# A change to a kernel

A Trainium2 kernel in raw Bass. Each change is traced through the code before it is run; then its result is given, and at the end why.

## The inputs

From the reference program:

~~~python
D_MODEL = 1024
BATCH = 1
SEQ = 1024
DEPTH = 2
DEC_BATCH = 8
DEC_SEQ = 1
PAST_LEN = 4096
PAGE_SIZE = 128
HEAD_DIM = 64
A_WIDTH = D_MODEL // 2
CONV_W = 3
B_HEADS = (D_MODEL // 2) // HEAD_DIM
B_KV_HEADS = 2
SWA_WINDOW = 128
C_WIDTH = D_MODEL // 2
POOL_WINDOWS = (2, 4, 8, 16)
POOL_GROUPS = len(POOL_WINDOWS)
POOL_GC = C_WIDTH // POOL_GROUPS
POOL_PAD = max(POOL_WINDOWS) - 1
D_HEADS = (D_MODEL // 2) // HEAD_DIM
DIL_PATTERNS = ((128, 1), (512, 4), (2048, 16))
DIL_MAX_WINDOW = max(w for w, _ in DIL_PATTERNS)
MEM_LEN = 256
CA_HEADS = 4
CA_HEAD_DIM = D_MODEL // CA_HEADS
FFN_HIDDEN = -(-8 * D_MODEL // (3 * 256)) * 256
N_EVEN = (DEPTH + 1) // 2
N_ODD = DEPTH // 2
EVEN_IN = 3 * A_WIDTH + (B_HEADS + 2 * B_KV_HEADS) * HEAD_DIM
EVEN_SPLITS = (A_WIDTH, 2 * A_WIDTH, 3 * A_WIDTH, 3 * A_WIDTH + B_HEADS * HEAD_DIM,
               3 * A_WIDTH + (B_HEADS + B_KV_HEADS) * HEAD_DIM)
EVEN_MIX = A_WIDTH + B_HEADS * HEAD_DIM
RMS_EPS = 1e-6
~~~

The reference program's inputs, by name, type and shape:

~~~text
x_prompt: float32 [1, 1024, 1024]
x_sample: float32 [8, 1, 1024]
mem_prompt: float32 [1, 256, 1024]
cache_conv: float32 [1, 8, 2, 512]
cache_swa_k: float32 [1, 8, 128, 2, 64]
cache_swa_v: float32 [1, 8, 128, 2, 64]
state_pool: float32 [1, 8, 15, 512]
cache_dil_k: float32 [1, 8, 2048, 8, 64]
cache_dil_v: float32 [1, 8, 2048, 8, 64]
cache_mem_k: float32 [2, 8, 256, 4, 256]
cache_mem_v: float32 [2, 8, 256, 4, 256]
norm_mix: float32 [2, 1024]
norm_ca: float32 [2, 1024]
norm_mem: float32 [2, 1024]
norm_ffn: float32 [2, 1024]
norm_final: float32 [1024]
w_in_even: float32 [1, 1024, 2304]
conv_w: float32 [1, 3, 512]
sinks: float32 [1, 8]
w_out_even: float32 [1, 1024, 1024]
w_in_odd: float32 [1, 1024, 2048]
pool_w: float32 [1, 4, 128, 128]
pool_scale: float32 [1, 512]
w_out_odd: float32 [1, 1024, 1024]
w_ca_q: float32 [2, 1024, 1024]
w_ca_kv: float32 [2, 1024, 2048]
w_ca_o: float32 [2, 1024, 1024]
w_ffn_in: float32 [2, 1024, 5632]
w_ffn_out: float32 [2, 2816, 1024]
~~~

## The kernel

This version passes the check below. Parts that the changes do not touch are left out, as marked.

~~~python
from contextlib import ExitStack
import numpy as np
import concourse.bass as bass
from concourse import mybir
F32 = mybir.dt.float32
F32R = mybir.dt.float32r
ALU = mybir.AluOpType
ACT = mybir.ActivationFunctionType
AX_X = mybir.AxisListType.X
P = 128
D = 1024
SEQ = 1024
BATCH_S = 8
TOK = SEQ + BATCH_S
CH = D // P
# ... lines 16 to 22 left out
HEAD = 64
PAIRS = 4
# ... lines 25 to 38 left out
PIECES = [(qb, 4 * part, min(4, qb + 1 - 4 * part), part == 0, 4 * part + 4 > qb)
# ... lines 40 to 42 left out
HALVES = [2 if piece[2] > 2 else 1 for piece in PIECES] + [1]
def halves_until(k):
    return sum(HALVES[:len(PIECES) if k == "sample" else k])
def blocks_of(k, half):
    return range(2 * half, min(2 * half + 2, PIECES[k][2]))
def place_in_half(h, b):
    return 512 * (b // 2) + 256 * h + P * (b % 2)
# ... lines 50 to 61 stand in the diff
            4: [("S", 4), ("T", 2), ("V", 1)],
            5: [("S", 5), ("T", 3), ("V", 2)],
            6: [("S", 6), ("T", 4), ("V", 3)],
            7: [("S", 7), ("T", 5), ("V", 4)],
            8: [("S", "sample"), ("T", 6), ("V", 5)],
            9: [("S", 8), ("T", 7), ("V", 6)],
            10: [("S", 9), ("V", 7)],
            11: [("S", 10), ("T", 8)],
            12: [("S", 11), ("T", 9), ("V", 8)]}
Q_AHEAD = (1, 2, 3)
DIL_DRAIN = {0: [("T", 10), ("V", 9)], 1: [("T", 11), ("V", 10)], 2: [("V", 11), ("T", "sample")], 3: [("V", "sample")],
# ... lines 73 to 182 left out
    for i, (name, turns, units, events) in enumerate(out):
# ... lines 184 to 191 left out
PHASES = phases()
# ... lines 193 to 195 left out
def at(event, phase, turn=0, k=0):
    base = CREDIT.get(event, 0)
    for name, turns, _, events in PHASES:
        per = events.get(event, 0)
        if name == phase:
            return turn * per + (base + k)
        base += turns * per
    raise KeyError(phase)
SOONER = [(t, q) for t in range(3) for q in range(3)]
# ... lines 205 to 219 left out
    bank = plan[p][0]
    before = [j for j in range(p - 1, -1, -1) if plan[j][0] == bank]
# ... lines 222 to 229 left out
def pairs_ahead(phase, turn=0):
    units = {name: n for name, _, n, _ in PHASES}
# ... lines 232 to 289 left out
def program(nc, dram):
    ctx = ExitStack()
    with ctx:
# ... lines 293 to 302 left out
        h_hi = place("h_hi", [P, CH, TOK], F32R)
        h_lo = place("h_lo", [P, CH, TOK], F32R)
# ... lines 305 to 330 left out
        (mix0, q0, k0, v0, vnat0, vnew0, qd0, ps0, smask0, drawn0, mask0, ks0, vs0, conv_u, cgate, conv_t, stash,
         cur, sink8, rs2) = over(
# ... lines 333 to 337 left out
            ("stash", [P, PAIRS, STASH], F32), ("cur", [P, STASH], F32), ("sink8", [P, 3], F32),
# ... lines 339 to 342 left out
        (mix1, p1_third, k1, v1, vnat1, vnew1, qd1, p1_ring, pt1, ps1, smask1, drawn1, mask1, kv_slot1, peak1, den1,
         binv1) = over(
            ("mix1", [P, CH, TOK], F32), ("p1_third", [P, TOK], F32), ("k1", [P, TOK], F32), ("v1", [P, TOK], F32),
            ("vnat1", [P, QB, P], F32), ("vnew1", [BATCH_S, P], F32), ("qd1", [P, BATCH_S, 32], F32),
            ("p1_ring", [P, 2, 1024], F32), ("pt1", [P, 1024], F32), ("ps1", [P, 385], F32), ("smask1", [P, 385], F32), ("drawn1", [P, 256], F32),
            ("mask1", [P, 1024], F32), ("kv_slot1", [P, BATCH_S * 384], F32), ("peak1", [P, 8], F32), ("den1", [P, 8], F32),
# ... lines 349 to 354 stand in the diff
            ("pool_b", [P, POOL_PAD + SEQ], F32), ("pool_d", [P, 2, TOK], F32), ("pool_s", [P, 2, BATCH_S], F32))
        g_hi, g_lo, mem_hi, mem_lo, ptc, qdc = over(
# ... lines 357 to 413 left out
        ps_t = ctx.enter_context(nc.psum_tensor("ps_turned", [P, 1024], F32))
# ... lines 415 to 425 left out
        sem = {n: ctx.enter_context(nc.semaphore(n)) for n in names}
# ... lines 427 to 432 left out
        stored = {n: ctx.enter_context(nc.semaphore(f"stored_{n}")) for n in ("k", "v", "u", "y", "past", "hid")}
        y_landed = [[ctx.enter_context(nc.semaphore(f"landed_y{n}_{name}")) for name in PRODUCTS] for n in range(2)]
        hid_landed = ctx.enter_context(nc.semaphore("landed_hid"))
        block = ctx.enter_context(nc.Block())
# ... lines 437 to 445 left out
        def _(sp):
            sp.dma_start(gains[:], dram["gains"]).then_inc(loads["gains"], 16)
            def unit_in(n, s, buf):
                sp.dma_start(buf, dram["w"][bass.ds(n, 1)].rearrange("a p n -> p (a n)")).then_inc(landed[s], 16)
# ... lines 450 to 470 left out
            for t, (a, b) in enumerate(TILES):
                for half in range(2):
                    sp.wait_ge(sem["answered"], at("answered", "norm_final", 0, 2 * t + half + 1))
                    c = slice(4 * half, 4 * half + 4)
                    sp.dma_start(dram["y"][:, c, a:b], answer[:, c, a:b]).then_inc(stored["y"], 16)
            sp.wait_ge(stored["past"], 32)
        @block.gpsimd
        def _(pool):
# ... lines 479 to 482 left out
            pool.sem_inc(stored["u"], 16)
            pool.sem_inc(stored["hid"], 16)
# ... lines 485 to 508 left out
            def pair(l, ph, i, m, second=w_raw[:, 1, :]):
# ... lines 510 to 517 left out
                def split(b):
                    if ph.startswith("ffnpre"):
                        place_, n = FIRST_SLOT[b], FIRST_ORDER.index(b)
                        if n < 2:
                            pool.wait_ge(sem["unit_started"], at("unit_started", ph, i))
                            pool.sem_inc(gate_sem["pool"], 1)
                            high(slot(w_hi, place_), block_of[b])
                            pool.wait_ge(sem["hi_split"], at("hi_split", ph, i, n + 1))
                        else:
                            pool.wait_ge(sem["hi_cast"], at("hi_cast", ph, i, FIRST_CASTS.index(b) + 1))
                            pool.sem_inc(gate_sem["pool"], 1)
                        low(slot(w_lo, place_), block_of[b], slot(w_hi, place_), "block_split")
                        return
                    else:
                        pool.wait_ge(sem["hi_cast"], at("hi_cast", ph, i, 7 * m + b + 1))
                        pool.sem_inc(gate_sem["pool"], 1)
                    low(slot(w_lo, b), block_of[b], slot(w_hi, b), "block_split")
                for s in range(2):
                    pool.wait_ge(landed[s], 16 * pairs_ahead(ph, i) + (16 * m + 16))
                if ph.startswith("ffnpre"):
                    pool.wait_ge(stored["k"], stored_before(l, 1, CA_HEADS))
# ... lines 539 to 600 left out
        def _(pe):
# ... lines 602 to 611 left out
                pe.wait_ge(sem["freed_dve"], at("freed_dve", phase))
# ... lines 613 to 628 left out
            def begin(phase, t, chunks, hi, lo, slot, u=0):
# ... lines 630 to 632 left out
                if chunks[0] == 0:
                    pe.wait_ge(sem["half_split"], at("half_split", phase, 0, u + 1))
                    if u == 0:
                        pe.wait_ge(sem["freed_dve"], bank_wait(phase, 0, t)[1])
                    else:
                        pe.wait_ge(sem["peaked"], at("peaked", f"att1_{PAIRS - 1}", 0, len(PIECES) + 1))
# ... lines 639 to 664 left out
            def turn_values(phase, turn, k, v, n, new):
                pe.wait_ge(sem[n[0]], n[1])
                pe.wait_ge(sem["mixed_out"], at("mixed_out", *new))
                for b in range(QB):
                    pe.transpose(ps_t[:, P * b:P * b + P], v[:, P * b:P * b + P], ident[:])
                pe.transpose(ps_o[0:BATCH_S, 0:P], v[:, SEQ:TOK], ident[:]).then_inc(sem["v_turned"], 1)
            def attention_step(phase, turn, kind, q, k, vnat, vnew, qd, p, pt, ps, ks, vs, drawn, emptied, part=0, slots=None, turn_v=None):
# ... lines 672 to 674 left out
                def step(what, job):
                    s, t = jobs_before + order_s(kind, job), jobs_before + order_t(job, n)
                    if what == "S":
# ... lines 678 to 703 left out
                        else:
                            kb, nb = key_blocks(kind, job)
# ... lines 706 to 715 left out
                    elif what == "T":
                        if job == 0:
                            if kind == "swa":
                                pe.wait_ge(sem["v_ready"], at("v_ready", "kv0", 0, 1))
                            pe.wait_ge(sem["mixed_out"], at("mixed_out", phase, turn, jobs_before))
# ... lines 721 to 733 left out
                        mm.then_inc(sem["turned"], 1)
# ... lines 735 to 740 left out
                    else:
                        if kind == "mem" and job == 0:
                            pe.wait_ge(sem["v_ready"], at("v_ready", phase, turn, part + 1))
                        pe.wait_ge(sem["turned_in"], at("turned_in", phase, turn, t + 1))
                        if job == n - 1:
                            pe.wait_ge(sem["drawn"], at("drawn", phase, turn, part + 1))
                        pe.wait_ge(sem["mixed_out"], at("mixed_out", phase, turn, jobs_before + min(t - jobs_before, n - 1)))
# ... lines 748 to 770 left out
                        else:
                            kb, nb = key_blocks(kind, job)
# ... lines 773 to 814 left out
            def cross(l):
# ... lines 816 to 822 left out
                last = None
                for h in range(CA_HEADS):
# ... lines 825 to 837 left out
                    pe.wait_ge(sem["freed_dve"], at("freed_dve", ph, 0, 7))
# ... lines 839 to 843 left out
                    pe.wait_ge(sem["freed_dve"], at("freed_dve", ph, 0, 9))
                    pe.wait_ge(sem["mixed_out"], at("mixed_out", ph))
# ... lines 846 to 849 left out
                    mm.then_inc(sem["v_turned"], 1)
# ... lines 851 to 863 left out
                            pe.wait_ge(sem["freed_dve"], bank_wait(ph, 0, 9)[1])
# ... lines 865 to 885 left out
                    last = step
# ... lines 887 to 894 left out
                            pe.wait_ge(sem["freed_dve"], done - 2)
                        elif b == 2:
                            pe.wait_ge(sem["freed_dve"], done - 1 + t)
# ... lines 898 to 900 left out
                            pe.wait_ge(sem["freed_dve"], done + 2 * FIRST_READS.index({3: 1, 6: 0, 5: 3}[b]) + t + 1)
# ... lines 902 to 933 left out
                    pe.wait_ge(sem["freed_dve"], at("freed_dve", f"ffnpre{l}", 0, 2 * FIRST_READS.index(0) + 1))
# ... lines 935 to 939 left out
                    pe.wait_ge(sem["freed_dve"], at("freed_dve", f"ffnpre{l}", 0, 2 * read_ + 2))
# ... lines 941 to 957 left out
                                pe.wait_ge(sem["freed_dve"], at("freed_dve", ph, i, back[bank]))
                            else:
                                pe.wait_ge(sem["freed_dve"], bank_wait(ph, i, p)[1])
# ... lines 961 to 979 left out
                            pe.wait_ge(sem["freed_dve"], at("freed_dve", ph, g, before))
# ... lines 981 to 998 left out
                        pe.wait_ge(sem["freed_dve"], at("freed_dve", ph, 0, (-3, -3, -2)[p]))
                    else:
                        pe.wait_ge(sem["freed_dve"], bank_wait(ph, 0, p)[1])
# ... lines 1002 to 1070 left out
            with pe.Fori(0, PAIRS) as i:
                step = attention_step("att0", i, "swa", q0, k0, vnat0, vnew0, qd0, p0, pt0, ps0, ks0, vs0, drawn0,
                                      [("v_ready", at("v_ready", "kv0", 0, 1))])
                def woven(position):
                    if position == 1:
                        pe.wait_ge(sem["freed_dve"], at("freed_dve", "att0", i, 3))
                    for what, job in WOVEN.get(position, ()):
                        step(what, job)
# ... lines 1079 to 1102 left out
            for g in range(4):
                p = unit("pool1", 0, g, p, TILES, h_hi, h_lo, chunk_ready("into_mix1") if g == 0 else None,
                         after=lambda t: behind(g, t))
            unit("att1pre", 0, 0, 0, TILES, h_hi, h_lo, slot=first_slot("att1pre"))
            pool_map(3)
            def dilated(i):
# ... lines 1109 to 1111 left out
                def score(k):
                    pe.wait_ge(sem["peaked"], at("peaked", ph, 0, SCORE_ORDER.index(k)))
                    if k == "sample":
                        pe.wait_ge(sem["q_spread"], at("q_spread", ph, 0, 1))
# ... lines 1116 to 1137 stand in the diff
                        for b in range(3):
                            pe.transpose(ps_t[:, P * b:P * b + P], ps1[:, P * b:P * b + P], ident[:])
                        pe.transpose(ps_t[0:BATCH_S, 384:512], sel["dil"][:], ident[:]).then_inc(sem["turned"], 1)
                        return
                    for half in range(HALVES[k]):
                        pe.wait_ge(sem["turned_in"], at("turned_in", ph, 0, done + half - 1 if k and HALVES[k - 1] > 1 else done))
# ... lines 1144 to 1147 left out
                        mm.then_inc(sem["turned"], 1)
                def mix(k):
                    done = halves_until(k)
                    if k == "sample":
                        pe.wait_ge(sem["turned_in"], at("turned_in", ph, 0, done + 1))
# ... lines 1153 to 1157 left out
                        todo += [(to(b), pt1[0:BATCH_S, row(3, b):row(3, b) + 32], vnew1[:, :]) for b in range(BATCH_S)]
                        for j, (o, w, a) in enumerate(todo):
                            mm = pe.matmul(o, w, a, start=(j < 4), stop=(j >= len(todo) - 4), skip_group_check=True)
# ... lines 1161 to 1166 stand in the diff
                        pe.wait_ge(sem["turned_in"], at("turned_in", ph, 0, done + half + 1))
                        for m in blocks_of(k, half):
                            for h in range(2):
                                r, at_ = HEAD * h, place_in_half(h, m)
                                mm = pe.matmul(ps_o[r:r + HEAD, 0:P], vnat1[:, kb + m, r:r + HEAD], pt1[:, at_:at_ + P],
                                               start=(opens and m == 0), stop=(closes and m == nb - 1), skip_group_check=True)
                        mm.then_inc(sem["mixed"], 1)
                    if closes:
                        pe.wait_ge(sem["inverted"], at("inverted", ph, 0, BIAS_ORDER.index(k) + 1))
                        c = 2 * (qb % 2)
                        for h in range(2):
                            r = HEAD * h
                            mm = pe.matmul(ps_o[r:r + HEAD, P:2 * P], inv1[:, c + h:c + h + 1].to_broadcast([P, HEAD]), ident[:],
                                           start=True, stop=True, skip_group_check=True)
                        mm.then_inc(sem["spread"], 1)
                def step(what, k):
                    past_waits()
                    if what == "S":
                        score(k)
                    elif what == "T":
                        turn(k)
                    elif what == "V":
                        mix(k)
                    else:
                        pe.wait_ge(sem["drawn"], at("drawn", ph, 0, 1))
                        for b in range(2):
                            mm = pe.transpose(ps_t[:, P * b:P * b + P], drawn1[:, P * b:P * b + P], ident[:])
                        mm.then_inc(sem["redrawn"], 1)
                return step
            last = None
            for i in range(PAIRS):
                ph, slot = f"att1_{i}", first_slot(f"att1_{i}")
                step = dilated(i)
                def drain(position):
                    for what, k in DIL_DRAIN.get(position, ()) if last else ():
                        last(what, k)
                def key(position):
                    if position == 1 and i == 0:
# ... lines 1205 to 1219 stand in the diff
                drain(0)
                if i not in Q_AHEAD:
                    unit(ph, 0, 0, 0, TILES, h_hi, h_lo, slot=slot, pause=lambda t: drain(2 * t + 1),
                         after=lambda t: drain(2 * t + 2))
                p = unit(ph, 0, 1, 3, TILES, h_hi, h_lo, slot=1 - slot, pause=lambda t: key(2 * t + 1),
                         after=lambda t: key(2 * t + 2))
                if i < PAIRS - 1:
# ... lines 1227 to 1234 stand in the diff
                         after=lambda t: fill(2 * t + 8))
# ... lines 1236 to 1243 stand in the diff
            ca_out(1)
            ffn(1)
        @block.scalar
        def _(act):
# ... lines 1248 to 1272 left out
                    act.wait_ge(sem["freed_dve"], at("freed_dve", phase, i, p + 1))
                    follow(phase, i, p, bass.ds(2 * i + p // 3, 1), *TILES[p % 3])
            def high_piece(mix, hi, t, q):
                c, (a, b) = slice(2 * q, 2 * q + 2), TILES[t]
                copy(hi[:, c, a:b], mix[:, c, a:b]).then_inc(sem["hi_ready"], 1)
            def split(phase, mix, hi, pieces):
                act.wait_ge(sem["mixed_out"], at("mixed_out", phase))
                act.wait_ge(sem["freed_dve"], at("freed_dve", phase))
                act.wait_ge(sem["tile_done"], at("tile_done", phase))
                for piece in pieces:
                    high_piece(mix, hi, *piece)
                act.wait_ge(sem["lo_ready"], at("lo_ready", phase, 0, 12))
            def values_in(vnat, vnew, phase, turn, k):
                act.wait_ge(sem["v_turned"], at("v_turned", phase, turn, k + 1))
                copy(vnat[:, :, :], ps_t[:, 0:1024].rearrange("p (b d) -> p b d", b=QB))
                copy(vnew[:, :], ps_o[0:BATCH_S, 0:P]).then_inc(sem["v_ready"], 1)
            def attention(phase, turn, kind, mix, chunk, p, pt, ps, drawn, part=0, values=None, store=None, ahead={}, redrawn=True):
# ... lines 1290 to 1294 left out
                for g, group in enumerate(groups(kind, emptying=True)):
                    if store and g == len(JOBS[kind]):
                        store()
                    for what, job in group:
# ... lines 1299 to 1307 left out
                                act.wait_ge(sem["turned"], at("turned", phase, turn, before + job - 1))
# ... lines 1309 to 1328 left out
                        elif what == "T":
                            act.wait_ge(sem["turned"], at("turned", phase, turn, t + 1))
# ... lines 1331 to 1336 left out
                            mm.then_inc(sem["turned_in"], 1)
                        elif what == "R":
# ... lines 1339 to 1350 left out
                            mm.then_inc(sem["mixed_out"], 1)
# ... lines 1352 to 1355 left out
                        else:
# ... lines 1357 to 1366 left out
                            mm.then_inc(sem["mixed_out"], 1)
            def cross(l):
                def redraw(h):
# ... lines 1370 to 1375 left out
                    mm.then_inc(sem["mixed_out"], 1)
                for h in range(CA_HEADS):
                    ph = f"cross{l}_{h}"
                    act.wait_ge(sem["tile_done"], at("tile_done", ph, 0, 1))
                    act.dma_start(kv_slotc[:, :], dram["mem_cache_k"][l, h]).then_inc(loads["k_slot"], 16)
                    if h:
                        redraw(h - 1)
                    act.wait_ge(sem["freed_dve"], at("freed_dve", ph, 0, 4))
                    act.dma_start(dram["mem_k"][l, h].rearrange("p c n -> p (c n)"), kc[:, :, :].rearrange("p c n -> p (c n)")).then_inc(stored["k"], 16)
                    def values_turned():
                        act.wait_ge(sem["freed_dve"], at("freed_dve", ph, 0, 9))
                        act.dma_start(dram["mem_v"][l, h].rearrange("p c n -> p (c n)"), mixc[:, 2 * h + 1, 512:1024]
                                      ).then_inc(stored["v"], 16)
                        act.wait_ge(sem["v_turned"], at("v_turned", ph, 0, 1))
                        copy(vnatc[:, :, :], ps_t[:, 512:1024].rearrange("p (m d) -> p m d", m=2)).then_inc(sem["v_ready"], 1)
                    def values_stored():
                        act.wait_ge(stored["v"], stored_before(l, 1, h + 1))
# ... lines 1393 to 1412 left out
                    act.wait_ge(sem["freed_dve"], at("freed_dve", f"caout{l}", i, p + 1))
# ... lines 1414 to 1474 left out
            def ffn(l):
# ... lines 1476 to 1481 left out
                            act.wait_ge(sem["freed_dve"], at("freed_dve", ph, i, p + 6))
# ... lines 1483 to 1485 left out
                def store(ph, i, step, event, buf, to, n):
                    act.wait_ge(sem[event], at(event, ph, i, n))
                    past_waits()
                    act.dma_start(to[bass.ds(step, 1)].rearrange("a p s n -> p (a s n)"), buf).then_inc(stored["hid"], 16)
# ... lines 1490 to 1542 left out
                def cast(b, ph, i, m, raw, later=0):
# ... lines 1544 to 1549 left out
                    block = block_of[b]
                    if b in (3, 5) and m == (ph == f"ffndown{l}"):
                        block = w_more[:, 0:512] if b == 3 else w_more[:, 512:1024]
                    copy(w_hi[:, b % 4 // 2, 512 * (b % 2):512 * (b % 2) + 512], block).then_inc(sem["hi_cast"], 1)
# ... lines 1554 to 1581 left out
                act.wait_ge(stored["hid"], 16 + HID_STORES * l + HID_STORES - 16)
# ... lines 1583 to 1601 left out
                    act.wait_ge(sem["freed_dve"], at("freed_dve", ph, 0, CH * t + n + 1))
                def square_of(t, n):
                    act.activation(sq_all[:, n, slice(*TILES[t])], x[:, n, slice(*TILES[t])], ACT.Square).then_inc(sem["squared"], 1)
                if l == 0:
                    for dst, name in ((pool_hist, "pool_hist"), (pool_w, "pool_w"), (pool_rcp, "pool_rcp"), (pool_gain, "pool_gain")):
                        act.dma_start(dst[:], dram[name]).then_inc(loads["pool1"], 16)
# ... lines 1608 to 1647 left out
            for half in range(2):
                c = slice(4 * half, 4 * half + 4)
                act.dma_start(x[:, c, 0:TILE], dram["x"][:, c, 0:TILE]).then_inc(loads[f"x0{half}"], 16)
            act.dma_start(x[:, :, TILE:TILE * 2], dram["x"][:, :, TILE:TILE * 2]).then_inc(loads["x1"], 16)
# ... lines 1652 to 1654 left out
            def high_parts(t):
                a, b = TILES[t]
                for n in range(CH):
# ... lines 1658 to 1661 left out
                    copy(h_hi[:, n, a:b], x[:, n, a:b], scale=gains[:, GAINS.index("mix0"), n:n + 1]).then_inc(sem["hi_ready"], 1)
# ... lines 1663 to 1668 left out
            act.dma_start(x[:, :, TILE * 2:TOK], dram["x"][:, :, TILE * 2:TOK]).then_inc(loads["x2"], 16)
            act.dma_start(ident[:], dram["ident"]).then_inc(loads["consts"], 16)
            act.dma_start(token_mask[:], dram["token_mask"]).then_inc(loads["consts"], 16)
# ... lines 1672 to 1674 left out
            for dst, name in ((ks0, "swa_k"), (vs0, "swa_v"), (stash, "stash"), (mask0, "mask0"), (smask0, "smask0")):
                act.dma_start(dst[:], dram[name]).then_inc(loads["att0"], 16)
# ... lines 1677 to 1681 left out
            act.dma_start(dram["conv_past"], dram["cache_conv"][:, 1, :]).then_inc(stored["past"], 16)
            act.dma_start(dram["pool_past"], dram["state_pool"][:, 1:, :]).then_inc(stored["past"], 16)
            act.wait_ge(loads["consts"], 32)
            act.wait_ge(sem["freed_dve"], at("freed_dve", "kv0", 0, 6))
            act.dma_start(dram["swa_k_out"], k0[:, SEQ - P:TOK]).then_inc(stored["k"], 16)
            act.dma_start(dram["swa_v_out"], v0[:, SEQ - P:TOK]).then_inc(stored["v"], 16)
            values_in(vnat0, vnew0, "kv0", 0, 0)
            with act.Fori(0, PAIRS) as i:
                def store_conv():
                    act.wait_ge(sem["freed_dve"], at("freed_dve", "att0", i, 9))
                    act.dma_start(dram["conv_out"][bass.ds(i, 1)].rearrange("a p n -> p (a n)"), conv_u[:, SEQ:2 + TOK]
                                  ).then_inc(stored["u"], 16)
                attention("att0", i, "swa", mix0, i + 4, p0, pt0, ps0, drawn0, store=store_conv)
            def out_and_memory(l, mix):
                ph = f"norm_ca{l}"
                act.wait_ge(sem["mixed_out"], at("mixed_out", f"split{l}"))
                act.wait_ge(sem["freed_dve"], at("freed_dve", f"split{l}"))
                act.dma_start(mem_raw[:], dram["mem"]).then_inc(loads[f"mem{l}"], 16)
# ... lines 1700 to 1720 left out
            act.dma_start(mask1[:], dram["mask1"]).then_inc(loads["att1"], 16)
            act.dma_start(smask1[:], dram["smask1"]).then_inc(loads["att1"], 16)
# ... lines 1723 to 1728 left out
            for g in range(4):
                act.wait_ge(sem["freed_dve"], at("freed_dve", "pool1", 0, 3 * g + 3))
                act.dma_start(dram["pool_out"][g], pool_u[:, SEQ:POOL_PAD + TOK]).then_inc(stored["u"], 16)
# ... lines 1732 to 1735 left out
            def load_slot(i, name, event):
                act.dma_start(kv_slot1[:, :], dram[name][i]).then_inc(loads[event], 16)
            def dilated(i):
                ph = f"att1_{i}"
                def exponential(k):
# ... lines 1741 to 1746 left out
                    qb, kb, nb, opens, _ = PIECES[k]
                    if opens and qb + 2 < QB:
                        act.wait_ge(sem["inverted"], at("inverted", ph, 0, BIAS_ORDER.index(CLOSING[QB - 3 - qb]) + 1))
                    for h in range(2):
                        piece = p1[k % 3][:, 512 * h:512 * h + P * nb]
                        c, d = 2 * (qb % 2) + h, 4 * (qb % 2) + (0 if opens else 2) + h
                        mm = act.activation(piece, piece, ACT.Exp, scale=1.0 / 8.0, bias=bias1[:, c:c + 1],
                                            accum_out=den1[:, d:d + 1])
# ... lines 1755 to 1769 stand in the diff
                            act.wait_ge(sem["mixed"], at("mixed", ph, 0, done))
                            act.wait_ge(sem["turned"], at("turned", ph, 0, done + 1))
                            copy(pt1[:, 0:384], ps_t[:, 0:384])
                            copy(pt1[0:BATCH_S, 384:512], ps_t[0:BATCH_S, 384:512]).then_inc(sem["turned_in"], 1)
                            return
                        for half in range(HALVES[k]):
                            act.wait_ge(sem["turned"], at("turned", ph, 0, done + half + 1))
                            act.wait_ge(sem["mixed"], at("mixed", ph, 0, done + half - 1 if k and HALVES[k - 1] > 1 else done))
                            w, c = P * len(blocks_of(k, half)), slice(512 * half, 512 * half + 512)
                            copy(pt1[:, c].rearrange("p (u n) -> p u n", u=2)[:, :, 0:w],
                                 ps_t[:, c].rearrange("p (u n) -> p u n", u=2)[:, :, 0:w]).then_inc(sem["turned_in"], 1)
                        if k == 9:
                            exponential(SCORE_ORDER[-1])
                    elif what == "V" and k == "sample":
                        act.wait_ge(sem["mixed"], at("mixed", ph, 0, sum(HALVES)))
                        copy(drawn1[:, 0:256], ps_o[:, 0:256]).then_inc(sem["drawn"], 1)
                        if i < PAIRS - 1:
                            load_slot(i + 1, "dil_k", "k_slot")
                    elif what == "R":
                        act.wait_ge(sem["redrawn"], at("redrawn", ph, 0, 1))
                        for h in range(2):
                            r = HEAD * h
                            mm = copy(mix1[r:r + HEAD, 4 + i, SEQ:TOK].rearrange("p (c n) -> p c n", c=2),
                                      ps_t[r:r + HEAD, h:h + 272].rearrange("p (c n) -> p c n", c=2)[:, :, 0:136:34])
                        mm.then_inc(sem["mixed_out"], 1)
                return step
            load_slot(0, "dil_k", "k_slot")
            act.wait_ge(sem["freed_dve"], at("freed_dve", "att1pre", 0, 3))
            act.dma_start(dram["dil_v_out"][0], v1[:, :]).then_inc(stored["v"], 16)
            last = None
# ... lines 1800 to 1815 stand in the diff
                    last(what, k)
            out_and_memory(1, mix1)
            cross(1)
            ffn(1)
            act.wait_ge(stored["k"], KV_STORES)
            act.wait_ge(stored["v"], KV_STORES)
            act.wait_ge(stored["u"], 16 * (PAIRS + 5))
            act.wait_ge(stored["y"], 16 * 6)
        @block.vector
        def _(dve):
# ... lines 1826 to 1854 left out
            def split(phase, mix, hi, lo, pieces, done=0):
                for n, (t, q) in enumerate(pieces):
                    c, (a, b) = slice(2 * q, 2 * q + 2), TILES[t]
                    dve.wait_ge(sem["hi_ready"], at("hi_ready", phase, 0, done + n + 1))
                    dve.tensor_tensor(lo[:, c, a:b], mix[:, c, a:b], hi[:, c, a:b].bitcast(F32), ALU.subtract
                                      ).then_inc(sem["lo_ready"], 1)
            def empty(phase, turn, p, out, factor, w=TILE):
                dve.wait_ge(sem["tile_done"], at("tile_done", phase, turn, p + 1))
                dve.tensor_tensor(out, lin[tile_plan(phase)[p][0]][:, 0:w], factor, ALU.mult).then_inc(sem["freed_dve"], 1)
# ... lines 1864 to 1871 left out
                                          ).then_inc(sem["freed_dve"], 1)
# ... lines 1873 to 1893 left out
                        dve.wait_ge(sem["turned"], at("turned", phase, turn, before + (0 if job == "sample" else max(0, job - RING[kind] + 1))))
# ... lines 1895 to 1940 left out
            def spread(q, qd, ph, turn, part, at_freed):
                dve.wait_ge(sem["freed_dve"], at_freed)
# ... lines 1943 to 1945 left out
                dve.tensor_copy(cols[HEAD:P, 1:2 * P:34], q[HEAD:P, SEQ:TOK]).then_inc(sem["q_spread"], 1)
            def cross(l):
                dve.wait_ge(stored["k"], stored_before(l, 1, 0))
                empty(f"crosspre{l}", 0, 0, kc[:, 0, :], mem_rs[:], MEM)
                for h in range(CA_HEADS):
# ... lines 1951 to 1962 left out
                    dve.wait_ge(sem["freed_dve"], at("freed_dve", ph, 0, 7))
# ... lines 1964 to 1986 left out
                    if h < CA_HEADS - 1:
                        dve.wait_ge(stored["k"], stored_before(l, 1, h + 1))
# ... lines 1989 to 2023 left out
                    dve.tensor_tensor(xs, lin[tile_plan(source)[p][0]][:, 0:TILE], xs, ALU.add).then_inc(sem["freed_dve"], 1)
# ... lines 2025 to 2036 left out
                            dve.wait_ge(sem["freed_dve"], at("freed_dve", source, i))
# ... lines 2038 to 2056 left out
                        dve.wait_ge(sem["freed_dve"], at("freed_dve", source, 3))
# ... lines 2058 to 2074 left out
                dve.wait_ge(sem["freed_dve"], at("freed_dve", source, 3, 4))
# ... lines 2076 to 2081 left out
                dve.wait_ge(sem["freed_dve"], at("freed_dve", source, 3, 5))
# ... lines 2083 to 2091 left out
                dve.wait_ge(sem["freed_dve"], at("freed_dve", source, 3, 6))
# ... lines 2093 to 2134 left out
                    dve.wait_ge(sem["freed_dve"], at("freed_dve", f"ffnpre{l}", 0, 2 * FIRST_READS.index(product) + 2))
# ... lines 2136 to 2153 left out
                        dve.wait_ge(sem["freed_dve"], at("freed_dve", ph, i, p + 2 * saved + t + 1))
# ... lines 2155 to 2160 left out
                    op_.then_inc(sem["freed_dve"], 1)
# ... lines 2162 to 2181 left out
                    dve.wait_ge(sem["freed_dve"], at("freed_dve", ph, i, p + 2 * b + 2))
# ... lines 2183 to 2192 left out
                        dve.wait_ge(sem["freed_dve"], at("freed_dve", ph, 0, 2 * FIRST_READS.index(product) + t + 1))
# ... lines 2194 to 2205 left out
                    op.then_inc(sem["freed_dve"], 1)
            def up_read(ph, i, b, stores):
                if b == 0:
                    dve.wait_ge(stored["hid"], stores)
# ... lines 2210 to 2215 left out
                    dve.wait_ge(sem["freed_dve"], at("freed_dve", ph, i, 2 * b + 2))
# ... lines 2217 to 2278 left out
                        dve.wait_ge(sem["freed_dve"], at("freed_dve", down_ph, GROUPS - 1, 14 * u + 2 * after + m + 1))
# ... lines 2280 to 2285 left out
                        dve.wait_ge(sem["freed_dve"], at("freed_dve", down_ph, g, 14 * u + 6 + m + 1))
# ... lines 2287 to 2295 left out
                    op.then_inc(sem["freed_dve"], 1)
# ... lines 2297 to 2325 left out
                    dve.tensor_tensor(xs, lin[tile_plan(ph)[k][0]][:, 0:TILE], xs, ALU.add).then_inc(sem["freed_dve"], 1)
# ... lines 2327 to 2404 left out
            dve.wait_ge(sem["v_ready"], at("v_ready", "kv0", 0, 1))
            dve.wait_ge(stored["v"], 16)
            with dve.Fori(0, PAIRS) as i:
                def step(k):
                    dve.wait_ge(dve_step, i * DVE_PER_TURN + (DVE_BASE + k))
# ... lines 2410 to 2420 left out
                for position in range(2 * FILL_TILES + 1):
# ... lines 2422 to 2432 left out
                    elif position % 2 == 0 and 3 <= f < 6:
                        if t == 0:
                            dve.wait_ge(stored["u"], 16 * i + 16)
                        dve.wait_ge(sem["freed_dve"], at("freed_dve", "att0", i, 3 + t + 1))
# ... lines 2437 to 2447 left out
                    if position == 12:
                        dve.wait_ge(sem["freed_dve"], at("freed_dve", "att0", i, 9))
                        dve.tensor_scalar(conv_t[:, 0:SEQ], conv_u[:, 0:SEQ], cur[:, 0:1], None, ALU.mult)
                        dve.tensor_scalar(conv_t[:, SEQ:TOK], past(0), cur[:, 0:1], None, ALU.mult).then_inc(dve_step, 1)
# ... lines 2452 to 2458 left out
            def out_and_memory(l, mix):
                ph = f"norm_ca{l}"
                dve.wait_ge(sem["mixed_out"], at("mixed_out", f"split{l}"))
# ... lines 2462 to 2490 left out
            for g, w in enumerate(POOL_WINDOWS):
                if g:
                    dve.wait_ge(sem["delta_ready"], at("delta_ready", "pool1", 0, g))
                    dve.wait_ge(stored["u"], 16 * (PAIRS + g + 1))
# ... lines 2495 to 2502 left out
                dve.wait_ge(sem["freed_dve"], at("freed_dve", "pool1", 0, 3 * g + 3))
# ... lines 2504 to 2523 left out
            dve.wait_ge(stored["u"], 16 * (PAIRS + 5))
# ... lines 2525 to 2529 left out
            def dilated(i):
                ph = f"att1_{i}"
                def peaks(k):
# ... lines 2533 to 2541 left out
                    qb, kb, nb, opens, closes = PIECES[k]
# ... lines 2543 to 2575 left out
                def scale(k):
                    qb = PIECES[k][0]
                    dve.wait_ge(sem["spread"], at("spread", ph, 0, QB - qb))
                    out = mix1[:, 4 + i, P * qb:P * qb + P]
                    dve.tensor_copy(out, ps_o[:, P:2 * P]).then_inc(sem["laid"], 1)
                    dve.wait_ge(sem["laid"], at("laid", ph, 0, QB - qb))
                    dve.tensor_tensor(out, ps_o[:, 0:P], out, ALU.mult).then_inc(sem["scaled"], 1)
# ... lines 2583 to 2591 stand in the diff
                        scale(k)
                    if (what, k) == ("S", 9):
                        invert("sample")
                return step
            last = None
            for i in range(PAIRS):
                ph = f"att1_{i}"
                step = dilated(i)
                def woven(table, position, do):
                    for what, k in table.get(position, ()) if do else ():
                        do(what, k)
                woven(DIL_DRAIN, 0, last)
                for position in range(1, 7) if i not in Q_AHEAD else ():
# ... lines 2605 to 2608 left out
                    woven(DIL_DRAIN, position, last)
                spread(q1_of[i], qd1, ph, 0, 0, at("freed_dve", ph, 0, 3))
                dve.wait_ge(stored["k"], 16 * (5 + i))
                for position in range(1, 7):
                    if position % 2 == 0:
                        t = position // 2 - 1
                        a, b = TILES[t]
# ... lines 2616 to 2622 stand in the diff
                for position in range(1, 7):
                    if position % 2 == 0 and i < PAIRS - 1:
# ... lines 2625 to 2631 stand in the diff
                        a, b = TILES[t]
                        empty(f"att1_{i + 1}", 0, t, q1_of[i + 1][:, a:b], rs[:, a:b])
                    woven(DIL_WIDE, position, step)
                last = step
            for position in range(5):
                woven(DIL_DRAIN, position, last)
            out_and_memory(1, mix1)
# ... lines 2639 to 2646 left out
def unit_list(i):
    def into(w, cols):
        return np.ascontiguousarray(w[:, cols].reshape(CH, P, P).transpose(1, 0, 2).reshape(P, D))
    def block(w, n):
        return into(w, slice(P * n, P * n + P))
# ... lines 2652 to 2654 left out
    units = []
    pair_cols = [np.r_[HEAD * c:HEAD * c + HEAD, HEAD * (4 + c):HEAD * (4 + c) + HEAD] for c in range(PAIRS)]
    for l in range(2):
        if l == 0:
            w = i["w_in_even"][0]
            b0, c0, x0, q0, k0, v0 = 0, 512, 1024, 1536, 2048, 2176
            units += [block(w[:, k0:], 0), block(w[:, v0:], 0)]
            for c in range(PAIRS):
                units += [into(w, q0 + pair_cols[c]), block(w[:, c0:], c), block(w[:, x0:], c), block(w[:, b0:], c)]
            wo = i["w_out_even"][0]
            wo = np.concatenate([wo[:512]] + [wo[512 + pair_cols[c]] for c in range(PAIRS)])
        else:
            w = i["w_in_odd"][0]
# ... lines 2668 to 2676 stand in the diff
        wk, wv = wkv[:, :D], wkv[:, D:]
        units.append(block(wk, 0))
        for h in range(CA_HEADS):
            units += [block(w, 2 * h + c) for w, c in ((wq, 0), (wk, 1), (wq, 1), (wv, 0), (wv, 1), (wk, 2))[:5 if h == CA_HEADS - 1 else 6]]
        units += [block(i["w_ca_o"][l], n) for n in range(CH)]
        wi, wo = i["w_ffn_in"][l], i["w_ffn_out"][l]
        units += [paired(wi, 0), paired(wi, 1)]
        for s in range(FFN_STEPS):
            units += [paired(wi[:, FFN:], 2 * s), paired(wi[:, FFN:], 2 * s + 1)]
            if s < FFN_STEPS - 1:
                units += [paired(wi, 2 * s + 2), paired(wi, 2 * s + 3)]
# ... lines 2688 to 2696 left out
def masks():
    def table(f, width):
# ... lines 2699 to 2749 left out
OUTS = {"y": (P, CH, TOK), "conv_past": (BATCH_S, 512), "pool_past": (BATCH_S, 14, 512), "swa_k_out": (P, P + BATCH_S),
        "swa_v_out": (P, P + BATCH_S), "conv_out": (PAIRS, P, 10), "pool_out": (4, P, 23), "dil_k_out": (PAIRS, P, TOK),
        "dil_v_out": (PAIRS, P, TOK), "mem_k": (2, CA_HEADS, P, 2, MEM), "mem_v": (2, CA_HEADS, P, 2, MEM)}
def kernel(**inputs):
# ... lines 2754 to 2757 left out
    dram = {n: nc.dram_tensor(f"in_{n}", a.shape, F32, kind="ExternalInput").ap() for n, a in arrays.items()}
    dram |= {n: nc.dram_tensor(f"out_{n}", s, F32, kind="ExternalOutput").ap() for n, s in OUTS.items()}
# ... lines 2760 to 2776 left out
~~~

## The check

Each version is built for the chip and then run in the instruction-level simulator with its race detector on. The run must end, and the outputs must be finite and agree with the reference within bounds. A version can fail by a data race, a semaphore race, a deadlock, NaN or inf, wrong values, a read of memory that it has not written, or a refusal by the build. The simulator fills memory that was never written with NaN and refuses most reads of bytes that still belong to an earlier tile. The race detector takes semaphore waits and drains, with what follows from them, as order. Queue order serves between TensorE's matmuls and transposes, except in the row-tile case below; on another engine it does not order a compute instruction's write after an earlier compute instruction's read, whatever the distance. It also counts as data races, when nothing orders them, two engines on one PSUM bank and 32-partition quadrant, reads included; two matmuls from different row tiles of one tiling mode into one bank and quadrant; and two Pool instructions in which different Q7 cores both read or both write the same 16 partitions, the cores being counted from each operand's start partition. A wait on an engine's compute instruction covers its earlier compute instructions. Most reads of SBUF or PSUM bytes last written under another tensor's name are refused, padding included.

## Change 1, to the kernel above

~~~diff
--- before.py
+++ after.py
@@ -50,12 +50,10 @@
 CLOSING = [k for k, piece in enumerate(PIECES) if piece[4]]
 BIAS_ORDER = [k for k in SCORE_ORDER if k == "sample" or PIECES[k][4]]
 DIL_KEY = {5: [("S", 0)]}
-DIL_FILL = {1: [("S", 1)],
-            2: [("S", 2), ("T", 0)],
-            3: [("S", 3), ("T", 1), ("V", 0), ("S", 4), ("T", 2), ("V", 1)],
-            4: [("S", 5), ("T", 3), ("V", 2), ("S", 6), ("T", 4), ("V", 3)],
-            5: [("S", 7), ("T", 5), ("V", 4), ("S", "sample"), ("T", 6), ("V", 5)],
-            6: [("S", 8), ("T", 7), ("V", 6), ("S", 9), ("V", 7), ("S", 10), ("T", 8), ("S", 11), ("T", 9), ("V", 8)]}
+LAST_VALUES = {1: [("S", 0)], 3: [("S", 1)], 5: [("S", 2), ("T", 0)]}
+LAST_FILL = [("S", 3), ("T", 1), ("V", 0), ("S", 4), ("T", 2), ("V", 1), ("S", 5), ("T", 3), ("V", 2), ("S", 6), ("T", 4), ("V", 3),
+             ("S", 7), ("T", 5), ("V", 4), ("S", "sample"), ("T", 6), ("V", 5), ("S", 8), ("T", 7), ("V", 6), ("S", 9), ("V", 7),
+             ("S", 10), ("T", 8), ("S", 11), ("T", 9), ("V", 8)]
 DIL_WIDE = {1: [("S", 1)],
             2: [("S", 2), ("T", 0)],
             3: [("S", 3), ("T", 1), ("V", 0)],
@@ -349,6 +347,7 @@
             ("binv1", [P, 8], F32))
         bias1, inv1 = binv1[:, 0:4], binv1[:, 4:8]
         q1_of = [mix1[:, 4 + i, :] for i in range(PAIRS)]
+        keys1 = [v1 if i == PAIRS - 1 else k1 for i in range(PAIRS)]
         p1 = [p1_ring[:, 0, :], p1_ring[:, 1, :], p1_third[:, 0:1024]]
         (_, pool_u, pool_a, pool_b, pool_d, pool_s) = over(
             ("mix1_", [P, CH, TOK], F32), ("pool_u", [P, POOL_PAD + TOK], F32), ("pool_a", [P, POOL_PAD + SEQ], F32),
@@ -1116,22 +1115,24 @@
                         pe.wait_ge(loads["k_slot"], 16 * (5 + i))
                         todo = [(ps_s[32 * (b % 4):32 * (b % 4) + 32, 0:384], qd1[:, b, :], ks[:, b, :]) for b in range(BATCH_S)]
                         todo += [(ps_s[32 * (b % 4):32 * (b % 4) + 32, 384:385], qd1[:, b, :],
-                                  k1[:, SEQ + b:SEQ + b + 1]) for b in range(BATCH_S)]
+                                  keys1[i][:, SEQ + b:SEQ + b + 1]) for b in range(BATCH_S)]
                         for j, (o, w, a) in enumerate(todo):
                             mm = pe.matmul(o, w, a, start=(j < 4), stop=(j >= len(todo) - 4), skip_group_check=True)
                     else:
                         qb, kb, nb, _, _ = PIECES[k]
-                        pe.wait_ge(sem["freed_dve"], at("freed_dve", ph, 0, 5 if k == 0 else 6))
+                        pe.wait_ge(sem["freed_dve"], at("freed_dve", ph, 0, 3 if i == PAIRS - 1 else 5 if k == 0 else 6))
                         for h in range(2):
                             r = HEAD * h
                             mm = pe.matmul(ps_s[:, 512 * h:512 * h + P * nb], q1_of[i][r:r + HEAD, P * qb:P * qb + P],
-                                           k1[r:r + HEAD, P * kb:P * kb + P * nb], start=True, stop=True)
+                                           keys1[i][r:r + HEAD, P * kb:P * kb + P * nb], start=True, stop=True)
                     mm.then_inc(sem["scored"], 1)
                 def turn(k):
                     pe.wait_ge(sem["exped"], at("exped", ph, 0, SCORE_ORDER.index(k) + 1))
                     done = halves_until(k)
-                    if k == 0:
+                    if k == 0 and i < PAIRS - 1:
                         pe.wait_ge(sem["v_ready"], at("v_ready", ph, 0, 1))
+                    if k == 0 and i == PAIRS - 1:
+                        pe.wait_ge(sem["mixed_out"], at("mixed_out", ph))
                     if k == "sample":
                         pe.wait_ge(sem["normed"], at("normed", ph, 0, 1))
                         pe.wait_ge(sem["turned_in"], at("turned_in", ph, 0, done))
@@ -1161,6 +1162,8 @@
                         mm.then_inc(sem["mixed"], 1)
                         return
                     qb, kb, nb, opens, closes = PIECES[k]
+                    if k == 0 and i == PAIRS - 1:
+                        pe.wait_ge(sem["v_ready"], at("v_ready", ph, 0, 1))
                     if opens:
                         pe.wait_ge(sem["scaled"], at("scaled", ph, 0, QB - 1 - qb))
                     for half in range(HALVES[k]):
@@ -1205,15 +1208,17 @@
                         pe.wait_ge(sem["pooled_out"], at("pooled_out", "pool1", 0, 12))
                     if i in Q_AHEAD:
                         drain(position)
+                    if i == PAIRS - 1:
+                        for what, k in LAST_VALUES.get(position, ()):
+                            step(what, k)
+                        return
                     if position == (5 if i in Q_AHEAD else 1):
                         turn_values(ph, 0, k1, v1, ("freed_dve", at("freed_dve", ph)), (ph, 0, 0))
                     for what, k in DIL_KEY.get(position, ()):
                         step(what, k)
                 def fill(position):
-                    for what, k in (DIL_WIDE if i + 1 in Q_AHEAD else DIL_FILL).get(position, ()):
+                    for what, k in DIL_WIDE.get(position, ()):
                         step(what, k)
-                        if i == PAIRS - 1 and what == "S" and k in range(4, 12):
-                            begin_out(k - 4)
                 def begin_out(n):
                     t, q = SOONER[n]
                     begin("out1", t, (2 * q, 2 * q + 1), h_hi, h_lo, 0)
@@ -1227,8 +1232,12 @@
                     unit(ph, 0, 2, p, TILES, h_hi, h_lo, slot=slot, pause=lambda t: fill(2 * t + 1),
                          after=lambda t: fill(2 * t + 2))
                 else:
-                    for position in range(1, 7):
-                        fill(position)
+                    pe.wait_ge(sem["turned_in"], at("turned_in", ph, 0, HALVES[0]))
+                    turn_values(ph, 0, v1, k1, ("freed_dve", at("freed_dve", ph, 0, 6)), (ph, 0, 0))
+                    for what, k in LAST_FILL:
+                        step(what, k)
+                        if what == "S" and k in range(5, 12):
+                            begin_out(k - 5)
                 if i + 1 in Q_AHEAD:
                     ahead = f"att1_{i + 1}"
                     unit(ahead, 0, 0, 0, TILES, h_hi, h_lo, slot=first_slot(ahead), pause=lambda t: fill(2 * t + 7),
@@ -1236,8 +1245,8 @@
                 last = step
             for position in range(5):
                 drain(position)
-                if position == 0:
-                    begin_out(8)
+                if position < 2:
+                    begin_out(7 + position)
             begin("out1", 0, range(6), h_hi, h_lo, 1, u=1)
             linear_out("out1", h_hi, h_lo, "split1")
             cross(1)
@@ -1755,15 +1764,15 @@
                     mm.then_inc(sem["exped"], 1)
                 def step(what, k):
                     past_waits()
-                    if i == PAIRS - 1 and what == "S" and k in range(1, 10):
+                    if i == PAIRS - 1 and what == "S" and k in range(3, 12):
                         act.wait_ge(sem["tile_done"], at("tile_done", ph, 0, 6))
-                        high_piece(mix1, h_hi, *SOONER[k - 1])
+                        high_piece(mix1, h_hi, *SOONER[k - 3])
                     if what == "S":
                         if SCORE_ORDER.index(k):
                             exponential(SCORE_ORDER[SCORE_ORDER.index(k) - 1])
                         if k == 9 and i < PAIRS - 1:
                             act.wait_ge(sem["freed_dve"], at("freed_dve", ph, 0, 9))
-                            act.dma_start(dram["dil_v_out"][i + 1], v1[:, :]).then_inc(stored["v"], 16)
+                            act.dma_start(dram["dil_k_out" if i + 1 == PAIRS - 1 else "dil_v_out"][i + 1], v1[:, :]).then_inc(stored["v"], 16)
                     elif what == "T":
                         done = halves_until(k)
                         if k == "sample":
@@ -1800,16 +1809,22 @@
             for i in range(PAIRS):
                 ph = f"att1_{i}"
                 step = dilated(i)
-                for position in range(5) if last else ():
-                    for what, k in DIL_DRAIN[position]:
+                for position in range(6) if last else ():
+                    for what, k in DIL_DRAIN.get(position, ()):
                         last(what, k)
+                    for what, k in LAST_VALUES.get(position, ()) if i == PAIRS - 1 else ():
+                        step(what, k)
                 values_in(vnat1, vnew1, ph, 0, 0)
                 act.wait_ge(sem["freed_dve"], at("freed_dve", ph, 0, 6))
-                act.dma_start(dram["dil_k_out"][i], k1[:, :]).then_inc(stored["k"], 16)
-                for table in (DIL_KEY, DIL_WIDE if i + 1 in Q_AHEAD else DIL_FILL):
-                    for position in sorted(table):
-                        for what, k in table[position]:
-                            step(what, k)
+                act.dma_start(dram["dil_v_out" if i == PAIRS - 1 else "dil_k_out"][i], k1[:, :]).then_inc(stored["k"], 16)
+                if i == PAIRS - 1:
+                    for what, k in LAST_FILL:
+                        step(what, k)
+                else:
+                    for table in (DIL_KEY, DIL_WIDE):
+                        for position in sorted(table):
+                            for what, k in table[position]:
+                                step(what, k)
                 last = step
             for position in range(5):
                 for what, k in DIL_DRAIN[position]:
@@ -2583,9 +2598,9 @@
                 def step(what, k):
                     if what == "S":
                         peaks(k)
-                        if i == PAIRS - 1 and k in range(2, 11):
+                        if i == PAIRS - 1 and k in range(3, 12):
                             past_waits()
-                            split("split1", mix1, h_hi, h_lo, SOONER[k - 2:k - 1], k - 2)
+                            split("split1", mix1, h_hi, h_lo, SOONER[k - 3:k - 2], k - 3)
                     elif what == "T" and k != "sample" and PIECES[k][4]:
                         invert(k)
                     elif what == "V" and k != "sample" and PIECES[k][4]:
@@ -2616,7 +2631,7 @@
                         empty(ph, 0, 3 + t, k1[:, a:b], rs[:, a:b])
                     if i in Q_AHEAD:
                         woven(DIL_DRAIN, position, last)
-                    woven(DIL_KEY, position, step)
+                    woven(LAST_VALUES if i == PAIRS - 1 else DIL_KEY, position, step)
                 if i < PAIRS - 1:
                     dve.wait_ge(sem["v_turned"], at("v_turned", ph, 0, 1))
                     dve.wait_ge(stored["v"], 16 * (6 + i))
@@ -2625,7 +2640,9 @@
                         t = position // 2 - 1
                         a, b = TILES[t]
                         empty(ph, 0, 6 + t, v1[:, a:b], rs[:, a:b])
-                    woven(DIL_WIDE if i + 1 in Q_AHEAD else DIL_FILL, position, step)
+                    woven(DIL_WIDE, position, step if i < PAIRS - 1 else None)
+                for what, k in LAST_FILL if i == PAIRS - 1 else ():
+                    step(what, k)
                 for position in range(7, 13) if i + 1 in Q_AHEAD else ():
                     if position % 2 == 0:
                         t = position // 2 - 4
@@ -2668,9 +2685,9 @@
             units += [block(w, g) for g in range(4)]
             units.append(block(w[:, 1536:], 0))
             for c in range(PAIRS):
-                units += [block(w[:, 512:], c), block(w[:, 1024:], c)]
+                units += [block(w[:, 512:], c), block(w[:, 1536 if c == PAIRS - 1 else 1024:], c)]
                 if c < PAIRS - 1:
-                    units.append(block(w[:, 1536:], c + 1))
+                    units.append(block(w[:, 1024 if c + 1 == PAIRS - 1 else 1536:], c + 1))
             wo = i["w_out_odd"][0]
         units += [block(wo, n) for n in range(CH)]
         wkv, wq = i["w_ca_kv"][l], i["w_ca_q"][l]
~~~

### Trace

1. Hunks in order.
   - Tables: `DIL_FILL` goes. `LAST_VALUES` puts S0 at position 1, S1 at 3, and S2 and T0 at 5. `LAST_FILL` opens S3, T1, V0.
   - `keys1`: pair 3 takes its keys from `v1`.
   - PE `score`: reads `keys1[i]`; pair 3 waits `freed_dve` 3.
   - PE `turn`: for pair 3, piece 0 waits `mixed_out` in place of `v_ready`.
   - PE `mix`: for pair 3, piece 0 gains the `v_ready` wait.
   - PE `key`, `fill` and the `else` branch: for pair 3, `turn_values` moves after T0 and after the values unit; `begin_out` is renumbered.
   - PE tail: `begin_out` 7 and 8.
   - ACT: `high_piece` moves to S3..S11, the outputs of pair 3 swap stores, and `LAST_VALUES` runs before `values_in`.
   - DVE: `split` moves to S3..S11, and the pair-3 loops follow the new tables.
   - `unit_list`: pair 3's key and value blocks trade places.

2. Do weights, buffers and outputs agree? For c=2 the third unit is now `w[:, 1024:]` block 3, which is keys. DVE's `empty("att1_2", 0, 6 + t, v1...)` puts them in `v1`. For c=3 the second unit is `w[:, 1536:]` block 3, which is values, and it goes to `k1`. `keys1[3]` is `v1`, and `turn_values(ph, 0, v1, k1, ...)` transposes its `v` argument, `k1`. ACT stores `v1` to `dil_k_out[3]` at S9 of pair 2, after `freed_dve` 9, and `k1` to `dil_v_out[3]`. The number of increments on each `stored` semaphore is unchanged. The data routing agrees.

3. Is waiting for `freed_dve` att1_3 3 enough for pair-3 scores? The three queries of att1_3 are emptied at positions 8, 10 and 12 of pair 2's DVE loop, after att1_2's empties 6..8 into `v1`. Count 3 of att1_3 therefore follows the writes of both `q1_of[3]` and `v1`. Closed by the program position and count of those increments.

4. Can `k1` be overwritten by values while pair 2's scores still read it? Pair 2's S11 is in its wide table, and DVE has done `peaks(11)` before the pair-3 loop. The store of `k1` is covered by `dve.wait_ge(stored["k"], 16 * (5 + i))`, 128 for i=3. No conflict appears.

5. T0 of pair 3 on `ps_t`. Previous users are pair 2's drains and the redrawn blocks, read by ACT's R step. T0 waits `at("mixed_out", "att1_3")`, the base after pair 2's R increment. ACT runs the drain positions up to 4 before its position-5 S2 and T0. T0's copies into `pt1` also wait for `mixed` at the pair's base. This holds.

6. `turn_values` after T0. `HALVES[0]` is 2 for a four-block piece. The PE waits `turned_in` 2, so ACT has read both halves of T0 from `ps_t`. Then `freed_dve` 6 (values emptied into `k1`) and `mixed_out` are waited for. Eight transposes fill all 1024 columns of `ps_t`, one goes to `ps_o`, and `v_turned` rises. ACT answers with `values_in`: `copy(vnat[:, :, :], ps_t[:, 0:1024]...)`, then the `ps_o` copy with `v_ready`. Up to here the order is sound.

7. What holds the next PE writer of `ps_t` behind that ACT read? The PE list continues S3, T1, V0.
   - S3 writes `ps_s`. It waits `peaked` 3, meaning peaks 0, 1 and 2. DVE did those at positions 1, 3 and 5, before the empty at position 6 that `freed_dve` 6 already covered. It also waits `freed_dve` 3, met earlier. Neither comes from `values_in`.
   - `begin_out` starts only at S5, so it adds nothing here.
   - T1 waits `at("exped", ph, 0, SCORE_ORDER.index(1) + 1)`, count 2. ACT's S1 runs exponential 0 and its S2 runs exponential 1. S2 is in `LAST_VALUES`, so count 2 is reached before `values_in`.
   - T1's `v_ready` wait: the guards are `k == 0 and i < PAIRS - 1` and `k == 0 and i == PAIRS - 1`. With k=1 neither applies.
   - T1's `turned_in` waits: `done` = 2 and `HALVES[0]` = 2, so half 0 waits 1 and half 1 waits 2. Both were met before `turn_values` by its preceding wait.

8. Does V0's new wait cover it? `if k == 0 and i == PAIRS - 1: pe.wait_ge(sem["v_ready"], ...)` sits in `mix`, and V0 is issued after T1. It protects `vnat1` and `ps_o` only. The old order had T0 as the first writer after `turn_values`, and T0 held the `v_ready` wait. Now the first writer of `ps_t` after `turn_values` is T1, which has none. T1 half 0 writes columns 0:512 and half 1 columns 512:1024, all of which `values_in` reads.

9. Can some other edge order them? ACT increments available after `values_in` are `v_ready`, the `k1` store, S3's `hi_ready` and `exped` 3, and `turned_in` 3. T1 waits on none of them. Its own `turned_in` wait in ACT comes later and orders the other direction. `past_waits()` runs in each step; its body is left out, and nothing printed makes it depend on ACT. Pair 3 always takes this path. The Trainium skill's PSUM page also says that TensorE writing a bank and quadrant while ScalarE reads it is a collision, not an arbitrated access, so timing luck is not order.

10. Remaining places. `high_piece` n is on ACT at S(n+3), `split` on DVE at S(n+3), and PE `begin_out(n)` at S(n+5) for n=0..6, then 7 and 8 in the drain: no cycle appears. ACT's wait for `tile_done` 6 protects `h_hi` against the values unit. `vnat1` is rewritten only after pair 2's V sample, which ACT passed through `mixed`. The scores during the values unit use `ps_s`, separate from the banks of `lin` that this unit writes.

11. Forecast: no routing fault or deadlock shows. The fault met first is PE T1 of att1_3 overwriting `ps_t` while ACT's `values_in` copy of the same bytes is unordered with it. It is present on every schedule as a missing edge, so a race detector that works from waits should report it as a data race, ahead of any wrong value.

Verdict before the run: it fails with a data race (chance of passing: 5 in 100).

### Result

The version failed with a data race.

~~~text
PsumBankConflict: PSUM bank conflict (core 0): Activation READ(ps_turned) and the earlier PE WRITE(ps_turned) both use PSUM bank 6, partitions 0-31, and nothing orders them: the earlier instruction is PE instruction #11771 and engine Activation is only synchronized with PE instructions through #11765.
Prior Instruction I-10127 :  PE Matmult out=[dt.float32@ps_turned_set+384:[[1024, 128], [1, 128]]] in=[dt.float32@ident_55_set:[[128, 128], [1, 128]], dt.float32@p1_ring_97_set+1664:[[2048, 128], [1, 128]]] start_tensor_calc=True stop_tensor_calc=True is_transpose=True tile_size=(128, 128) tile_position=(0, 0)  update:S[turned]++1
Current Instruction I-18798 : ACT Activation wait:S[v_turned]>=9 out=[dt.float32@vnat1_94_set:[[1024, 128], [1, 1024]]] in=[dt.float32@ps_turned_set:[[1024, 128], [1, 1024]], 0, 1, 0] func=ActivationFunctionType.Copy 
~~~

## Trying a fix

Steps 7 to 9 found it. PE #11771 is T1's transpose of `p1_ring` offset 1664, piece 1, head 1, block 1, into `ps_turned` column 384; I-18798 is `values_in`'s copy, ordered only through #11765. T1 needs `v_ready`; V0's wait comes too late.

~~~diff
--- before.py
+++ after.py
@@ -1134,4 +1134,6 @@
                     if k == 0 and i == PAIRS - 1:
                         pe.wait_ge(sem["mixed_out"], at("mixed_out", ph))
+                    if k == 1 and i == PAIRS - 1:
+                        pe.wait_ge(sem["v_ready"], at("v_ready", ph, 0, 1))
                     if k == "sample":
                         pe.wait_ge(sem["normed"], at("normed", ph, 0, 1))
~~~

`v_ready` rises on the copy after the `ps_t` read, so it covers that read, and T1 now waits for it. No count changes. ACT reaches `values_in` with only S0, S1, S2 and T0 of pair 3 behind it, all issued by PE before `turn_values`, so no cycle appears. What remains is a second fault that the first hid, perhaps in the left-out `peaks` waits for the earlier S0 and S1. Chance of passing: 84 in 100.

The patched version passed the check.

The run met no second fault behind the first, the earlier S0 and S1 included, where the forecast named the left-out `peaks` waits only as a guess. That holds as far as the check goes; the patched version was not run on a chip. The patch cures the fault with a missing edge and keeps the whole change. V0's `v_ready` wait in `mix` is now redundant, since V0 follows T1 on the PE, and could go.

## Why change 1 failed

The deciding rule, in the check and on the PSUM page of the Trainium skill, is that two engines on one bank and quadrant need an order. In the kernel before the change T0 was the next writer of `ps_t` after `turn_values`, and it held the `v_ready` wait. A chip could be harmed too: where the two accesses meet, the page gives an error and mostly wrong read data, and T1 may overwrite the values before the copy. That was not run.

The trace in hindsight. Steps 7 and 8 decided it: they listed T1's waits with counts and saw that V0's `v_ready` wait comes too late. Step 9 correctly found no other edge, but its phrase about T1's "own `turned_in` wait in ACT" is false: ACT's T1 waits on `turned` and `mixed` and increments `turned_in`. The slip does not touch the forecast.

Step 9 rested on the unprinted body of `past_waits()`, and step 10 took `ps_s` as separate from the banks of `lin` that the values unit writes although the allocation is not printed. The patched version keeps the weight swap, the renumbered `begin_out` and `high_piece`, and T0's `mixed_out` wait, which settles steps 2, 5 and 10 as far as the check goes.

To carry over. When a block that fills a PSUM tensor for another engine to read is moved in a matmul sequence, find the next TensorE writer of the same banks and quadrants in the new order and check that a wait, its own or an earlier one, orders it after the read. A wait that only the consumer of the copied result holds is not enough when that consumer comes later.
